# A change to a kernel

A Trainium2 kernel in raw Bass. Each change is traced through the code before it is run; then its result is given, and at the end why.

## The inputs

From the reference program:

~~~python
D_MODEL = 1024
BATCH = 1
SEQ = 256
DEPTH = 1
N_MIXERS = 4
CHUNK = 64
CONV_K = 5
PLE_DIM = 256
GDN_QK_HEADS = 8
GDN_V_HEADS = 16
GDN_HEAD_DIM = 128
GDN_KEY_WIDTH = GDN_QK_HEADS * GDN_HEAD_DIM
GDN_VAL_WIDTH = GDN_V_HEADS * GDN_HEAD_DIM
GDN_CONV_CH = 2 * GDN_KEY_WIDTH + GDN_VAL_WIDTH
GDN_IN = GDN_CONV_CH + GDN_VAL_WIDTH + 4 * GDN_V_HEADS
M2_D_INNER = 2 * D_MODEL
M2_HEAD_DIM = 64
M2_HEADS = M2_D_INNER // M2_HEAD_DIM
M2_GROUPS = 4
M2_HEADS_PER_GROUP = M2_HEADS // M2_GROUPS
M2_STATE = 128
M2_CONV_CH = M2_D_INNER + 2 * M2_GROUPS * M2_STATE
M2_IN = M2_D_INNER + M2_CONV_CH + 2 * M2_HEADS
HG_EXPAND = 128
HG_HEADS = D_MODEL // HG_EXPAND
HG_WIDTH = HG_HEADS * HG_EXPAND
HG_IN = 5 * HG_WIDTH
GLA_HEADS = 4
GLA_KEY_WIDTH = D_MODEL // 2
GLA_VAL_WIDTH = D_MODEL
GLA_K = GLA_KEY_WIDTH // GLA_HEADS
GLA_V = GLA_VAL_WIDTH // GLA_HEADS
GLA_GATE_RANK = 16
GLA_GATE_TEMP = 16.0
GLA_IN = 2 * GLA_KEY_WIDTH + 2 * GLA_VAL_WIDTH + 2 * GLA_GATE_RANK
def setup_inputs(seed=0):
    out = dict(first_inputs(seed))
    for name, value in second_inputs(seed + 1).items():
        if name != "x":
            out[name + "_2"] = value
    return out
def setup_inputs(seed=0):
    import zlib
    import numpy as np
    out = dict(_drawn_inputs(seed))
    spreads = {}
    factors = {'gdn_norm_w': 2.805,
     'moe_b_group': 8.0,
     'moe_b_router': 4.663,
     'e_norm_2': 2.729,
     'e_g_head_2': 4.725,
     'e_s_pool_2': 5.519,
     'o_norm_2': 3.845,
     'o_g_kv_2': 8.0,
     'o_g_q_2': 8.0,
     'o_g_k_2': 8.0}
    for name, (base, spread) in spreads.items():
        noise = np.random.default_rng([zlib.crc32(name.encode()), seed]).standard_normal(out[name].shape)
        drawn = base * np.exp(spread * noise) if base else spread * noise
        out[name] = jnp.asarray(drawn.astype(out[name].dtype))
    for name, factor in factors.items():
        out[name] = (out[name] * factor).astype(out[name].dtype)
    return out
~~~

## The kernel

This version passes the check below. Parts that the changes do not touch are left out, as marked.

~~~python
import numpy as np
import concourse.bass as bass
from concourse import mybir
F32 = mybir.dt.float32
ALU = mybir.AluOpType
ACT = mybir.ActivationFunctionType
AX, AXY = mybir.AxisListType.X, mybir.AxisListType.XY
P = 128
T = 256
NT = T // P
D = 1024
KT = D // P
UC = 256
# ... lines 14 to 16 left out
EXPERTS, TOPK, HID, GROUPS = 32, 2, 256, 4
# ... lines 18 to 23 left out
GRP = 4
# ... lines 25 to 28 left out
RING = (15, 14, 13, 12, 11, 10, 4, 5, 9, 8, 7, 6, 16, 17, 0, 1, 2, 3, 18, 19, 20, 21, 22, 23)
SEL = 64
BUCKETS, MAXDIST = 32, 128
ALPHA = 2.0 ** 0.25
BIG = 1e30
LEVELS = ((1,), (2, 4), (8, 16))
# ... lines 35 to 40 stand in the diff
U_GOUT = U_GDN + 3 * QKH
U_MOE = U_GOUT + 8
U_PE = U_MOE + 3 * EXPERTS
U_POOL = U_PE + 5
U_EIN = U_POOL + 1
# ... lines 46 to 55 left out
def runs(first, end):
    u = first
    while u < end:
        for size in (4, 2, 1):
            slots = sorted(RING[(u + e) % NSLOT] for e in range(size))
            low = slots[0]
            beside = slots == list(range(low, low + size)) and (low, size) != (18, 2)
# ... lines 63 to 66 left out
class Signal:
    def __init__(self, sem, base, step):
        self.sem, self.base, self.step, self.n = sem, base, step, 0
    def up(self):
        self.n += self.step
        return self.sem, self.step
# ... lines 73 to 75 left out
    def last(self):
        assert self.base + self.n > 0
        return self.sem, self.base + self.n
# ... lines 79 to 81 left out
    def of(self, engine, name, step=1):
# ... lines 83 to 93 left out
def constants():
# ... lines 95 to 131 left out
    flat = lambda g: {k: np.ascontiguousarray(v.reshape(P, -1).astype(np.float32)) for k, v in g.items()}
# ... lines 133 to 139 left out
class Build:
    def __init__(self, nc, ins, out):
        self.nc, self.ins, self.out = nc, ins, out
        self.signals = Signals(nc)
        self.multiplied = [Signal(nc.alloc_semaphore(f"slot{s}_multiplied"), 0, 1) for s in range(NSLOT)]
        self.arrived = [Signal(nc.alloc_semaphore(f"slot{s}_arrived"), 0, 16) for s in range(NSLOT)]
        self.landed = [[] for s in range(NSLOT)]
        self.stored = Signal(nc.alloc_semaphore("output_stored"), 0, 16)
        self.ps = nc.alloc_psum_tensor("ps", [P, 8, 512], F32)
        self.slots = nc.alloc_sbuf_tensor("slots", [P, 6, KT, UC], F32)
# ... lines 150 to 155 left out
        self.xt = nc.alloc_sbuf_tensor("xt", [P, KT, T], F32)
        self.rms = nc.alloc_sbuf_tensor("rms", [P, 16], F32)
        self.yt = nc.alloc_sbuf_tensor("yt", [P, 16, T], F32)
# ... lines 159 to 162 left out
        self.top = 0
# ... lines 164 to 178 left out
    def bank(self, b, n=512, at=0):
        return self.ps[:, b, at:at + n]
# ... lines 181 to 186 left out
    def slot(self, s):
        if s < 6:
            return self.slots[:, s]
        if s in (16, 17):
            return self.yt[:, (s - 16) * 8:(s - 15) * 8, :]
        if s == 19:
            return self.xt[:, :, :]
        if s > 19:
            return self.extra[:, s - 20]
        at = 0 if s == 18 else ARENA - (16 - s) * KT * UC
        return self.arena[:, at:at + KT * UC].rearrange("p (a b) -> p a b", a=KT)
# ... lines 198 to 200 left out
    def flat(self, s):
        return self.slot(s).rearrange("p a b -> p (a b)")
    def emptied(self, slot):
        if self.landed[slot]:
            self.nc.sync.wait_ge(*self.multiplied[slot](len(self.landed[slot])))
    def landing(self, slot):
        return self.landed[slot][self.multiplied[slot].n]
    def lands(self, *slots):
        up = self.arrived[slots[0]].up()
# ... lines 210 to 212 left out
    def fill(self, slot, unit):
        self.emptied(slot)
        self.nc.sync.dma_start(self.slot(slot), self.ins["wu"][unit]).then_inc(*self.lands(slot))
    def fill_run(self, run, name, n):
        low, size = min(run), len(run)
# ... lines 218 to 225 left out
        self.nc.sync.dma_start(all_of, self.ins[name][n]).then_inc(*self.lands(*range(low, low + size)))
    def project(self, lhs, units, halves, emptied=None, slots=(0, 1, 2, 3), base=0):
        M, groups, done = self.nc.tensor, 4 // halves, []
        for i in range(units // halves):
# ... lines 230 to 232 left out
            for h in range(halves):
                s = slots[(i * halves + h) % len(slots)]
                M.wait_ge(*self.landing(s))
# ... lines 236 to 244 left out
        M = self.nc.tensor
# ... lines 246 to 255 left out
        A, n = self.nc.scalar, len(banks)
# ... lines 257 to 266 left out
        al, g, new = self.alloc, Place(), self.signals.of
# ... lines 268 to 286 left out
        two_w, dm_at, rows = eight(), eight(), eight()
# ... lines 288 to 307 left out
        g.ac, g.mt, g.X, g.Y, g.V, g.T2 = (al(n, [P, 2, 4, 32]) for n in ("ac", "mt", "X", "Y", "V", "T2"))
# ... lines 309 to 313 left out
        HK = KT // 2
# ... lines 315 to 325 left out
        g.halves = (slice(0, H2), slice(H2, P))
# ... lines 327 to 387 left out
    def gdn_sync(self, g):
        SP, I = self.nc.sync, self.ins
# ... lines 390 to 392 left out
        first = I["wu"][U_GDN]
# ... lines 394 to 455 left out
    def gdn_tensor(self, g):
        M, c, bank, ps = self.nc.tensor, self.c, self.bank, self.ps
# ... lines 458 to 479 left out
        def z_product(p, m):
            HK, xt, b = KT // 2, self.xt, g.banks["z", p, m]
            one, two = self.slots[:, 2], self.slots[:, 4]
            t1, t2, t4 = g.z_mixes
# ... lines 484 to 658 left out
        def out_product(q, n):
            a, b = g.out_pairs[q]
            one, two, y, rows = self.slots[:, a], self.slots[:, b], self.yt, g.out_rows
            t1, t2, t4 = g.out_mixes
# ... lines 663 to 697 left out
        HK = KT // 2
# ... lines 699 to 702 left out
        for half in range(2):
# ... lines 704 to 739 left out
        for part in range(2):
# ... lines 741 to 832 left out
        for cg in range(4):
# ... lines 834 to 837 left out
        M, s = self.nc.tensor, OUT_SLOTS[1][cg]
# ... lines 839 to 852 left out
        A, bank, two, col, ps, hx = self.nc.scalar, self.bank, self.two, self.col, self.ps, g.halves
# ... lines 854 to 1114 left out
    def gdn_vector(self, g):
        V, bank, ps, hx, c = self.nc.vector, self.bank, self.ps, g.halves, self.c
        flat = lambda a: a.rearrange("p a b i -> p (a b i)")
        by_cc = lambda a: a.rearrange("p a b i -> p a (b i)")
        eights = lambda a: a.rearrange("p a b i -> p (a b) i")
        halves = lambda a: a.rearrange("p d v e -> p d (v e)")
# ... lines 1121 to 1143 left out
        def sums(h):
            V.wait_ge(*g.unit_sums(h + 1))
            both = bank(2, 4).rearrange("p (c z) -> p c z", c=2)
# ... lines 1147 to 1182 left out
        def products(h, k):
            V.wait_ge(*g.twos(2 * h + k))
            both = bank(4).rearrange("p (m z i) -> p m z i", z=2, i=32)
# ... lines 1186 to 1214 left out
        def out(h, n):
            V.wait_ge(*g.avs(2 * h + n + 1))
            o, src = g.o[h % 2], bank(5).rearrange("p (d n) -> p d n", d=2)
            both = lambda a: a.rearrange("p c v e -> p c (v e)")
# ... lines 1219 to 1235 left out
        HK = KT // 2
        def mix_z_rows():
            for half in range(2):
                V.wait_ge(*g.xt_in[half](1))
            y11, y12, y21, y22 = (self.xt[:, k:k + HK, t * P:(t + 1) * P] for t in range(NT) for k in (0, HK))
# ... lines 1241 to 1247 left out
        def mix_z(p, n):
            b11, b21, b12, b22 = (self.slots[:, s, k:k + HK] for s in (2, 4) for k in (0, HK))
            t1, t2, t4 = g.z_mixes
# ... lines 1251 to 1289 left out
        def mix_out_rows(n):
            y11, y12, y21, y22 = (self.yt[:, k:k + HK, t * P:(t + 1) * P] for t in range(NT) for k in (0, HK))
# ... lines 1292 to 1305 left out
        def mix_out(q, n):
            a, b = g.out_pairs[q]
            b11, b21, b12, b22 = (self.slots[:, s, k:k + HK] for s in (a, b) for k in (0, HK))
            t1, t2, t4 = g.out_mixes
# ... lines 1310 to 1328 left out
        def fold_out(q, n):
# ... lines 1330 to 1332 left out
            first, second, third = g.out_firsts[q], g.out_second, g.out_third
# ... lines 1334 to 1546 left out
    def moe(self):
        al, g, new = self.alloc, Place(), self.signals.of
        self.top = 0
        NG, FT = GROUPS + EXPERTS, HID // P
        g.rows = al("rows", [P, 2, D])
# ... lines 1552 to 1557 left out
        g.best, g.top = (al(n, [P, NT, EPG]) for n in ("best", "top"))
# ... lines 1559 to 1561 left out
        g.sg, g.hm = (al(n, [P, HID]) for n in ("sg", "hm"))
# ... lines 1563 to 1576 left out
        g.half = lambda b: self.bank(b).rearrange("p (k s) -> p k s", k=KT // 2)
        g.loaded, g.route_in = new("SP", "moe_inputs_in", 16), new("SP", "route_inputs_in", 16)
        (g.turned, g.raw_turned, g.folded, g.spread, g.routed, g.counted, g.spill_max, g.gathered_a, g.gathered, g.sw_turned,
         g.h_turned, g.downed, g.scattered) = (
            new("PE", n) for n in ("x_turned_in_banks", "raw_x_turned", "route_sums", "norm_rows_spread", "routed", "counted", "spill_max",
                                   "gathered_low",
                                   "gathered", "weights_turned", "hidden_turned", "down_product", "scattered"))
        g.below_top, g.below_exp = new("DVE", "below_top"), new("ACT", "below_top_exp")
        g.first_rows, g.first_rows_in = new("PE", "first_rows_multiplied"), new("SP", "first_rows_in", 16)
        g.half_scattered = [new("PE", f"last_step_scattered{b}") for b in range(2)]
        g.low_in, g.og_b = new("SP", "last_low_weights_in", 16), new("ACT", "last_high_out_kept")
        (g.var_ln, g.var_exp, g.group_exp, g.top_exp, g.raw_kept, g.scaled, g.xt_kept, g.xg_a, g.silu, g.swt_kept,
         g.ht_kept, g.og_a) = (
            new("ACT", n) for n in ("var_ln", "var_exp", "group_exp", "top_exp", "raw_x_kept", "rows_scaled", "xt_kept",
                                    "low_rows_kept",
                                    "gate_silu", "weights_kept", "hidden_kept", "low_out_kept"))
        (g.x_added, g.stats_made, g.wgb_made, g.nm_made, g.var, g.normed, g.step, g.shifted, g.top_gap, g.selected, g.spilled, g.sw_made,
         g.sb_made, g.xg_v, g.hm_made, g.og_v, g.centred, g.xt_kept_v) = (
            new("DVE", n) for n in ("x_added", "stats_made", "route_weights_folded", "mean_scaled", "variance", "x_normed", "vector_step", "logits_shifted", "top_gap",
                                    "selected", "any_spilled", "weights_placed", "rows_placed", "high_rows_kept",
                                    "hidden_made", "high_out_kept", "rows_centred", "high_xt_kept"))
        g.spill_in, g.spill_hidden, g.spill_turned, g.spill_downed, g.spill_over, g.spill_silu, g.spill_kept, \
            g.spill_made, g.spill_share, g.spill_x_turned, g.spill_x_kept = (
                Signal(self.nc.alloc_semaphore(n), 0, step) for n, step in (
                    ("spilled_weights_in", 16), ("spilled_products", 1), ("spilled_turned", 1),
# ... lines 1602 to 1607 stand in the diff
        self.moe_vector(g)
        for i in range(BRANCH_STEP + 1):
            self.hidden_tensor(g, i)
            self.hidden_scalar(g, i)
            self.hidden_vector(g, i)
# ... lines 1613 to 1642 left out
        self.normed, self.norm2 = g.normed, g
        self.embed()
    def moe_sync(self, g):
        SP, I = self.nc.sync, self.ins
# ... lines 1647 to 1659 left out
        for rows in (slice(0, KT // 2), slice(KT // 2, KT)):
            for u in range(NSLOT, NSLOT + GRP):
# ... lines 1662 to 1666 left out
                SP.dma_start(self.slot(s)[:, rows], I["wu"][U_MOE + u][:, rows]).then_inc(
# ... lines 1668 to 1670 left out
    def moe_sync_rest(self, g):
        SP, I = self.nc.sync, self.ins
        last = range(3 * EXPERTS - GRP, 3 * EXPERTS)
# ... lines 1674 to 1680 left out
        for b in range(2):
            for u in last:
                s = RING[u % NSLOT]
                part = lambda a: a.rearrange("p (f n) -> p f n", f=2)[:, :, b * 512:(b + 1) * 512]
                if b == 0:
                    SP.wait_ge(*self.multiplied[s](len(self.landed[s])))
                SP.dma_start(part(self.flat(s)), part(I["wu"][U_MOE + u].rearrange("p a b -> p (a b)"))).then_inc(
                    *(self.lands(s) if b else g.low_in.up()))
        self.fill(4, U_PE + 4)
        for cg, s in enumerate(GATE_SLOTS):
# ... lines 1691 to 1695 left out
    def moe_tensor(self, g):
        M, bank, c = self.nc.tensor, self.bank, self.c
        FT, NG = HID // P, GROUPS + EXPERTS
        def turn_raw(u):
            t, k0, n, b, added = g.raw_units[u]
            M.wait_ge(*g.x_added(added))
            if u > 1:
                M.wait_ge(*g.raw_kept(u - 1))
            for k in range(n):
                q = M.transpose(bank(b, P, k * P), self.x[:, t, (k0 + k) * P:(k0 + k + 1) * P], c["ident"])
            q.then_inc(*g.raw_turned.up())
        def route(u):
            t, k0, n, b, added = g.raw_units[u]
            M.wait_ge(*g.raw_kept(u + 1))
# ... lines 1710 to 1733 left out
        self.projected = [self.out_done(2), self.out_done(4)] + [
            self.multiplied[OUT_SLOTS[1][cg]].last() for cg in (1, 2, 3)]
# ... lines 1736 to 1751 left out
    def gather(self, g, i):
        M, bank = self.nc.tensor, self.bank
# ... lines 1754 to 1756 left out
        if i == 1:
            M.wait_ge(*g.normed(2))
# ... lines 1759 to 1766 left out
        M, bank, c, FT = self.nc.tensor, self.bank, self.c, HID // P
        for half in range(2):
# ... lines 1769 to 1803 left out
    def step_slots(self, i, j):
        slots = [RING[(12 * i + 4 * j + e) % NSLOT] for e in range(GRP)]
        for s in slots:
            self.nc.tensor.wait_ge(*self.landing(s))
        return slots
    def down(self, g, i):
        M, FT = self.nc.tensor, HID // P
        slots = self.step_slots(i, 2)
# ... lines 1812 to 1828 left out
        M = self.nc.tensor
# ... lines 1830 to 1837 left out
        M, FT, n = self.nc.tensor, HID // P, STEPS - 1
        slots = [RING[(12 * n + 8 + e) % NSLOT] for e in range(GRP)]
# ... lines 1840 to 1864 left out
        A = self.nc.scalar
# ... lines 1866 to 1896 left out
        A = self.nc.scalar
# ... lines 1898 to 1911 left out
        A = self.nc.scalar
# ... lines 1913 to 1916 left out
    def norm_tensor(self, g, row, t, banks):
        M = self.nc.tensor
        M.wait_ge(*g.centred(t + 1))
        for j in range(2):
            for k in range(4):
                q = M.transpose(self.bank(banks[j], P, k * P), self.x[:, t, (4 * j + k) * P:(4 * j + k + 1) * P],
                                self.c["ident"])
            q.then_inc(*g.turned.up())
    def norm_scalar(self, g, row, t):
        A, var = self.nc.scalar, g.stats[:, t, 25:26]
        n = 2 * row + t + 1
        A.wait_ge(*g.var(n))
        A.activation(var, var, ACT.Ln, bias=self.col(1)).then_inc(*g.var_ln.up())
        A.wait_ge(*g.var_ln(n))
        A.activation(var, var, ACT.Exp, scale=-0.5).then_inc(*g.var_exp.up())
    def norm_kept_scalar(self, g, row, t, bank):
        A = self.nc.scalar
# ... lines 1934 to 1940 left out
        V = self.nc.vector
# ... lines 1942 to 1948 left out
        V, st, x = self.nc.vector, g.stats, self.x[:, t]
# ... lines 1950 to 1952 left out
        V, x, w, b = self.nc.vector, self.x[:, t], g.rows[:, 0], g.rows[:, 1]
# ... lines 1954 to 1965 left out
        V, c, bank, m = self.nc.vector, self.c, self.bank, g.m
# ... lines 1967 to 2069 left out
    def hidden_vector(self, g, i):
        V, bank = self.nc.vector, self.bank
# ... lines 2072 to 2084 left out
        V.tensor_tensor(g.hm[:, :], g.sg[:, :], bank(2, HID, HID), ALU.mult).then_inc(*g.hm_made.up())
        if i + 1 < STEPS:
            V.wait_ge(*g.gathered(i + 2))
            V.tensor_copy(g.xg[:, 4:8], g.half(1)).then_inc(*g.xg_v.up())
    def high_out(self, g, i):
        V = self.nc.vector
# ... lines 2091 to 2105 left out
        M, FT, bank = self.nc.tensor, HID // P, self.bank
# ... lines 2107 to 2138 left out
    def spill_scalar(self, g):
        A, FT = self.nc.scalar, HID // P
        for j in range(KT // 2):
            A.wait_ge(*g.spill_x_turned(j + 1))
            A.activation(self.xt[:, 2 * j:2 * j + 2, :], self.two(j), ACT.Copy).then_inc(*g.spill_x_kept.up())
# ... lines 2144 to 2154 left out
        V = self.nc.vector
# ... lines 2156 to 2165 left out
    def moe_last_tensor(self, g):
        self.last_down(g)
        self.nc.tensor.wait_ge(*g.loaded(1))
        self.nc.tensor.wait_ge(*self.landing(4))
        self.embed_p(g, 2)
    def embed_p(self, g, cg):
        wp = self.flat(4).rearrange("p (f n) -> p f n", f=2)
        for t in range(NT):
            for f in range(2):
                q = self.nc.tensor.matmul(self.bank(cg, UC, t * UC), g.pt[:, f, t * P:(t + 1) * P],
                                          wp[:, f, cg * UC:(cg + 1) * UC], start=(f == 0), stop=(f == 1),
                                          skip_group_check=True)
        return q
    def moe_end_tensor(self, g):
# ... lines 2180 to 2182 left out
        self.nc.tensor.wait_ge(*g.xt_kept(1))
        self.nc.tensor.wait_ge(*g.xt_kept_v(1))
    def moe_end_scalar(self, g):
        A = self.nc.scalar
# ... lines 2187 to 2193 left out
    def moe_end_vector(self, g):
        V = self.nc.vector
        V.wait_ge(g.spill_over.sem, 1)
        st = g.stats
        def add(t, half):
            V.wait_ge(*g.half_scattered[half](t + 1))
            x = self.x[:, t, half * 512:(half + 1) * 512]
            V.scalar_tensor_tensor(x, x, ALPHA, self.bank(4 + 2 * t + half), ALU.mult, ALU.add).then_inc(*g.step.up())
            V.wait_ge(*g.step.last())
        def stats(t, half):
            V.bn_stats(st[:, t, 6 * half:6 * half + 6], self.x[:, t, half * 512:(half + 1) * 512]).then_inc(*g.step.up())
        def variance(t):
            V.wait_ge(*g.step.last())
# ... lines 2207 to 2211 left out
        stats(0, 1)
        variance(0)
        add(1, 1)
        self.norm_centre(g, 1, 0)
        stats(1, 1)
# ... lines 2217 to 2229 stand in the diff
            new("PE", "raw_x_turned_again"), new("ACT", "raw_x_kept_again"), new("ACT", "x_squared"))
        self.xe = self.yt[:, 0:KT, :]
        g.embedded_p = self.multiplied[4](self.multiplied[4].n + 1)
        self.embed_sync(g)
        self.embed_tensor(g)
        self.embed_scalar(g)
        self.embed_vector(g)
    def embed_sync(self, g):
        SP = self.nc.sync
# ... lines 2239 to 2274 stand in the diff
        for j in range(2):
            for t in range(NT):
                q = M.transpose(self.bank(c, P, j * T + t * P), self.x[:, t, (2 * c + j) * P:(2 * c + j + 1) * P],
                                self.c["ident"])
# ... lines 2279 to 2288 stand in the diff
            for k in (2 * c, 2 * c + 1):
                q = A.activation(self.xe[:, k, :], self.bank(c, T, k % 2 * T), ACT.Copy, scale=self.enorm[:, k:k + 1])
            q.then_inc(*self.raw_kept.up())
        def square(c):
            A.wait_ge(*self.embedded(c + 1))
# ... lines 2294 to 2323 stand in the diff
        g.late_at = al("late", [P, const_map("late")[1]])
        self.const_views("late", g.late_at)
        self.const_views("pool", self.slots[:, 4].rearrange("p a b -> p (a b)"))
        g.ecw, g.bif = al("ecw", [P, 16, 4]), al("bif", [P, 2 * AH])
        g.feat, g.st = al("feat", [P, FEATS]), al("st", [P, 4])
        self.even_feat, self.even_top = g.feat, self.top
        self.wki, self.rb = al("wki", [P, KT, P]), al("rb", [BUCKETS, CH])
        self.wkc = self.beside(22, UC + IH)
        self.top = self.even_top
# ... lines 2333 to 2342 left out
        HK = KT // 2
# ... lines 2344 to 2346 left out
        g.mixes = [[quarter(self.flat(20 + b)[:, 0:HK * UC]), quarter(self.flat(20 + b)[:, HK * UC:2 * HK * UC]),
                    quarter(raw[:, b * HK * UC:(b + 1) * HK * UC])] for b in range(2)]
        g.u1, g.u2, g.u3 = (g.pT[:, n, :] for n in range(3))
# ... lines 2350 to 2381 left out
    def even_sync(self, g):
        SP, I = self.nc.sync, self.ins
        SP.wait_ge(*self.embedded(4))
# ... lines 2385 to 2394 left out
        for s in (20, 21):
            SP.wait_ge(*self.multiplied[s].last())
# ... lines 2397 to 2403 left out
        for s in (22, 23):
            SP.wait_ge(*self.multiplied[s].last())
        SP.dma_start(self.wkc[:, :, :], I["w_kc"]).then_inc(*self.odd_in.up())
        for i, order in enumerate(((1, 3, 0, 2), (1, 3, 0, 2))):
            for s in order:
# ... lines 2409 to 2415 stand in the diff
                    M.wait_ge(*g.diag_made(1))
                    for t in range(NT):
# ... lines 2418 to 2423 stand in the diff
                M.wait_ge(*self.landing(s))
                for n in range(2):
                    for k in range(KT):
                        q = M.matmul(bank(s, T, T * n), self.slots[:, s, k, n * P:(n + 1) * P],
                                     self.xe[:, k, :], start=(k == 0), stop=(k == KT - 1), skip_group_check=True)
                q.then_inc(*self.multiplied[s].up())
                g.qk_done.append(self.multiplied[s].last())
# ... lines 2431 to 2433 left out
        for t in range(NT):
            for k in range(KT):
                q = M.matmul(bank(5 * t, UC + 2 * AH), self.xe[:, k, t * P:(t + 1) * P], g.wvg[:, k, :], start=(k == 0),
                             stop=(k == KT - 1), skip_group_check=True)
        q.then_inc(*g.values_gates.up())
        g.projected = [g.values_gates(1)] + self.project_on(g, 1, 1)
# ... lines 2440 to 2489 left out
        M.wait_ge(*self.landing(4))
        M.wait_ge(*self.landing(5))
# ... lines 2492 to 2534 left out
        HK = KT // 2
        into = {1: bank(0, UC), 2: bank(0, UC, UC), 6: bank(1, UC), 5: bank(2, UC), 3: bank(2, UC, UC),
                7: bank(3, UC), 4: bank(3, UC, UC)}
        def product(n, h, rows, weights):
            for k in range(HK):
                q = M.matmul(into[n], rows[:, k, :], weights[:, k, :], start=(h == 1 and k == 0 and n in (1, 5, 6, 7)),
                             stop=(h == 0 and k == HK - 1), skip_group_check=True)
            return q
# ... lines 2543 to 2548 left out
        def out_first_half(p):
# ... lines 2550 to 2556 left out
            product(1, h, y[:, 0:HK, 0:P], self.slots[:, a, 0:HK]).then_inc(*g.out_products.up())
# ... lines 2558 to 2565 left out
            product(7, h, s[:, 2], self.slots[:, b, 0:HK]).then_inc(*g.out_products.up())
# ... lines 2567 to 2570 left out
            product(2, h, y[:, HK:KT, 0:P], self.slots[:, a, HK:KT]).then_inc(*g.out_products.up())
            M.wait_ge(*g.out_mix(4 * u + 4))
            product(4, h, y[:, HK:KT, P:2 * P], t4).then_inc(*self.multiplied[a].up())
# ... lines 2574 to 2576 left out
            product(5, h, s[:, 0], t1).then_inc(*g.out_products.up())
# ... lines 2578 to 2581 left out
            product(6, h, s[:, 1], t2).then_inc(*g.out_products.up())
            M.wait_ge(*g.out_in[u][1])
            M.wait_ge(*g.out_rows_made(4))
            product(3, h, s[:, 3], self.slots[:, b, HK:KT]).then_inc(*self.multiplied[b].up())
            g.out_units.append([self.multiplied[s].last() for s in (a, b)])
        def out_second_half(p):
# ... lines 2588 to 2591 left out
            product(1, h, y[:, 0:HK, 0:P], self.slots[:, a, 0:HK]).then_inc(*g.out_products.up())
            M.wait_ge(*g.out_mix(4 * u + 3))
            M.wait_ge(*g.out_rows_made(6))
            product(6, h, s[:, 1], t2).then_inc(*g.out_products.up())
            M.wait_ge(*g.out_rows_made(7))
            product(7, h, s[:, 2], self.slots[:, b, 0:HK]).then_inc(*g.out_products.up())
            product(5, h, s[:, 0], t1).then_inc(*g.out_products.up())
            M.wait_ge(*g.za_kept(4))
            M.wait_ge(*g.out_first(p + 1))
            product(2, h, y[:, HK:KT, 0:P], self.slots[:, a, HK:KT]).then_inc(*g.out_products.up())
            M.wait_ge(*g.out_mix(4 * u + 4))
            M.wait_ge(*g.out_folds(9 * p + 2))
            product(4, h, y[:, HK:KT, P:2 * P], t4).then_inc(*self.multiplied[a].up())
# ... lines 2605 to 2607 left out
            product(3, h, s[:, 3], self.slots[:, b, HK:KT]).then_inc(*self.multiplied[b].up())
# ... lines 2609 to 2614 left out
        M = self.nc.tensor
# ... lines 2616 to 2621 left out
    def project_pair(self, g, p):
        M, xe, HK = self.nc.tensor, self.xe, KT // 2
        a, b = 2 * (p % 2), 2 * (p % 2) + 1
        first, second, third, fourth = (self.bank(n, UC) for n in range(4))
        t1, t2, t4 = g.mixes[p % 2]
        def product(into, rows, weights, more=False):
            for k in range(HK):
                q = M.matmul(into, rows[:, k, :], weights[:, k, :], start=(k == 0 and not more), stop=(k == HK - 1),
                             skip_group_check=True)
            return q
# ... lines 2632 to 2635 left out
        product(first, xe[:, 0:HK, 0:P], self.slots[:, a, 0:HK]).then_inc(*g.pair_products.up())
# ... lines 2637 to 2640 left out
        product(second, g.rows_mixed[:, 1], t2).then_inc(*g.pair_products.up())
# ... lines 2642 to 2644 left out
        product(fourth, g.rows_mixed[:, 2], self.slots[:, b, 0:HK]).then_inc(*g.pair_products.up())
        if p > 0:
            M.wait_ge(*g.folds(5 * p))
        product(third, g.rows_mixed[:, 0], t1).then_inc(*g.pair_products.up())
        M.wait_ge(*g.first_kept(p + 1))
        product(first, xe[:, HK:KT, 0:P], self.slots[:, a, HK:KT], more=True).then_inc(*g.pair_products.up())
# ... lines 2651 to 2658 left out
        M, done = self.nc.tensor, []
# ... lines 2660 to 2672 left out
        A, bank = self.nc.scalar, self.bank
        r = self.rms[:, 8:8 + NT]
        A.wait_ge(*g.sums_made(1))
        A.activation(r, r, ACT.Ln, scale=1.0 / D, bias=self.col(0)).then_inc(*g.st_ln.up())
        A.wait_ge(*g.st_ln(1))
        A.activation(r, r, ACT.Exp, scale=-0.5).then_inc(*g.st_exp.up())
# ... lines 2679 to 2696 left out
        for cg in range(1, 4):
# ... lines 2698 to 2762 left out
        for cg in range(4):
# ... lines 2764 to 2776 left out
    def even_vector(self, g):
        V, c, bank = self.nc.vector, self.c, self.bank
# ... lines 2779 to 2820 left out
        HK, xe, mixed = KT // 2, self.xe, g.rows_mixed
# ... lines 2822 to 2828 left out
        def mix_weights(p):
            a, b = 2 * (p % 2), 2 * (p % 2) + 1
            b11, b21, b12, b22 = (self.slots[:, s, k:k + HK] for s in (a, b) for k in (0, HK))
            t1, t2, t4 = g.mixes[p % 2]
# ... lines 2833 to 2845 left out
        def fold(p, n):
# ... lines 2847 to 2909 left out
        def mix_out(u, n):
            h = 1 - u % 2
            b11, b21, b12, b22 = (self.slots[:, s, k:k + HK] for s in (h, 2 + h) for k in (0, HK))
            t1, t2, t4 = g.mixes[u % 2]
# ... lines 2914 to 2926 left out
        def mix_rows(h, n):
            y, s = self.yt[:, h * KT:(h + 1) * KT], g.out_rows[h]
            y11, y12, y21, y22 = (y[:, k:k + HK, t * P:(t + 1) * P] for t in range(NT) for k in (0, HK))
# ... lines 2930 to 2998 left out
    def odd(self):
        al, g, new = self.alloc, Place(), self.signals.of
        self.top = 0
        g.late_at = al("late", [P, const_map("late")[1]])
        self.const_views("late", g.late_at)
        self.top, g.feat = self.even_top, self.even_feat
# ... lines 3005 to 3051 left out
        HK = KT // 2
        flat, quarter = (lambda a: a.rearrange("p a b -> p (a b)")), (lambda a: a.rearrange("p (k n) -> p k n", k=HK))
        g.out_rows = self.xt[:, :, :].rearrange("p a b -> p (a b)").rearrange("p (s k i) -> p s k i", s=4, k=HK)
        halves = [quarter(flat(a)[:, n * HK * UC:(n + 1) * HK * UC])
# ... lines 3056 to 3079 left out
    def odd_sync(self, g):
        SP, I = self.nc.sync, self.ins
# ... lines 3082 to 3092 left out
    def odd_tensor(self, g):
        M, c, bank = self.nc.tensor, self.c, self.bank
# ... lines 3095 to 3097 left out
        for cg in range(4):
# ... lines 3099 to 3158 left out
        def gates(part):
            u, n, k0 = part // 4, part % 4 // 2, 4 * (part % 2)
            if part % 4 == 0:
                M.wait_ge(*self.landing(u))
                M.wait_ge(*(g.expand_kept(4), g.expand_kept(4), g.z_kept(2), g.out_made(1))[u])
            for k in range(k0, k0 + 4):
                q = M.matmul(bank(g.z_banks[u], T, n * T), self.slots[:, u, k, n * P:(n + 1) * P], self.xt[:, k, :],
                             start=(n == 0 and k == 0), stop=(k == KT - 1), skip_group_check=True)
            if part % 4 == 3:
                q.then_inc(*self.multiplied[u].up())
                g.z_done.append(self.multiplied[u].last())
# ... lines 3170 to 3218 left out
        def out_product(q, n):
            a, b = 2 * q, 2 * q + 1
            one, two, y, rows = self.slots[:, a], self.slots[:, b], g.ot, g.out_rows
            t1, t2, t4 = g.out_mixes[q]
# ... lines 3223 to 3258 left out
        HK = KT // 2
# ... lines 3260 to 3303 left out
        A, bank = self.nc.scalar, self.bank
        r = self.rms[:, 8:8 + NT]
        A.wait_ge(*g.sums_made(1))
        A.activation(r, r, ACT.Ln, scale=1.0 / D, bias=self.col(0)).then_inc(*g.st_ln.up())
        A.wait_ge(*g.st_ln(1))
        A.activation(r, r, ACT.Exp, scale=-0.5).then_inc(*g.st_exp.up())
# ... lines 3310 to 3401 left out
        A.activation(qn, qn, ACT.Exp, scale=-0.5).then_inc(*g.q_exp.up())
# ... lines 3403 to 3413 left out
    def odd_vector(self, g):
        V, c, bank = self.nc.vector, self.c, self.bank
# ... lines 3416 to 3494 left out
        part = lambda a, t, half: a[:, 4 * half:4 * half + 4, t * P:(t + 1) * P]
# ... lines 3496 to 3504 left out
        def gate(half, b):
            z = part(g.zt, 1, half)
            V.wait_ge(*g.z_made(2 * half + 2))
            V.wait_ge(*g.shares_spread(half + 1))
            V.tensor_tensor(z, z, self.four(b), ALU.mult).then_inc(*g.gate_made.up())
        HK = KT // 2
        def mix_out(q, n):
            b11, b21, b12, b22 = (self.slots[:, s, k:k + HK] for s in (2 * q, 2 * q + 1) for k in (0, HK))
            t1, t2, t4 = g.out_mixes[q]
# ... lines 3514 to 3528 left out
        def mix_rows(n):
            y11, y12, y21, y22 = (g.ot[:, k:k + HK, t * P:(t + 1) * P] for t in range(NT) for k in (0, HK))
# ... lines 3531 to 3545 left out
        def fold_out(q, n):
# ... lines 3547 to 3549 left out
            first, second, third = g.out_firsts[q], g.out_second, g.out_third
# ... lines 3551 to 3628 left out
def layout(I):
    A = {}
# ... lines 3631 to 3640 left out
    halves = lambda w: pack_units(w).transpose(1, 0, 2, 3, 4).reshape(-1, P, KT, UC)
# ... lines 3642 to 3687 left out
    A["xt"] = ktile(np.ascontiguousarray(I["x"][0].T))
    return A
KEEP = ["x", "gdn_a_log", "gdn_dt_bias", "gdn_norm_w", "ln_g", "ln_b", "e_b_if_2", "rel_bias_2"]
def arrays_of(inputs):
    I = {k: np.asarray(v) for k, v in inputs.items()}
    A = layout(I)
    for k in KEEP:
        A[k] = I[k]
# ... lines 3696 to 3705 left out
    A = arrays_of(inputs)
# ... lines 3707 to 3711 left out
~~~

## The check

Each version is built for the chip and then run in the instruction-level simulator with its race detector on. The run must end, and the outputs must be finite and agree with the reference within bounds. A version can fail by a data race, a semaphore race, a deadlock, NaN or inf, wrong values, a read of memory that it has not written, or a refusal by the build. The simulator fills memory that was never written with NaN and refuses most reads of bytes that still belong to an earlier tile.

## Change 1, to the kernel above

~~~diff
--- before.py
+++ after.py
@@ -35,6 +35,9 @@
 NSLOT = 24
 SCRATCH = 1024
 GATE_SLOTS = (15, 14, 13, 12)
+GATE_ORDER = ((0, 1), (0, 2), (1, 1), (1, 2), (0, 4), (0, 7), (0, 6), (0, 5), (1, 4), (1, 7), (0, 3), (1, 6), (1, 5), (1, 3))
+FOLD_ORDER = ((0, "11"), (1, "11"), (0, "u2"), (0, "u3"), (0, "21"), (0, "22"), (0, "12"),
+              (1, "u2"), (1, "u3"), (1, "21"), (1, "22"), (1, "12"))
 TAKEN = -2.0 ** 126
 ARENA = 27500
 U_GDN = 0
@@ -1602,6 +1605,19 @@
                     ("spilled_downed", 1), ("spilled_over", 1), ("spilled_silu", 1), ("spilled_kept", 1),
                     ("spilled_made", 1), ("spilled_share", 1), ("spilled_x_turned", 1), ("spilled_x_kept", 1)))
         self.enorm_in = new("SP", "even_norm_in", 16)
+        HK = KT // 2
+        halves = [self.flat(s)[:, n * HK * UC:(n + 1) * HK * UC].rearrange("p (k n) -> p k n", k=HK)
+                  for s in (11, 10, 9) for n in range(2)]
+        g.gate_mixes = (halves[0:3], halves[3:6])
+        g.gate_rows = self.flat(8).rearrange("p (s k i) -> p s k i", s=4, k=HK)
+        g.gate_sums = [[self.flat(7)[:, (3 * q + n) * UC:(3 * q + n + 1) * UC] for n in range(3)] for q in range(2)]
+        g.gate_products, g.gate_first = new("PE", "gate_products"), new("ACT", "gate_first_kept")
+        g.gate_mix, g.gate_rows_made, g.gate_folds = (
+            new("DVE", n) for n in ("gate_weights_mixed", "gate_rows_mixed", "gates_folded"))
+        g.gate_last = new("DVE", "last_gate_sum")
+        g.gated_sums = self.flat(6).rearrange("p (c t n) -> p c t n", c=4, t=NT)
+        g.gate_product = lambda q, m: g.gate_products(GATE_ORDER.index((q, m)) + 1)
+        g.gate_fold = lambda q, n: g.gate_folds(FOLD_ORDER.index((q, n)) + 1)
         self.moe_sync(g)
         self.moe_tensor(g)
         self.moe_scalar(g)
@@ -2217,13 +2233,89 @@
         variance(1)
         self.norm_kept_vector(g, 1, 0, 5)
         self.norm_centre(g, 1, 1)
+        for n in (1, 2, 4):
+            self.mix_gates(g, 0, n)
         self.norm_kept_vector(g, 1, 1, 7)
+        self.mix_gate_rows(g)
+        self.mix_gates(g, 0, 3)
+        self.fold_gates(g, 0, "11")
+        for n in (1, 2, 4, 3):
+            self.mix_gates(g, 1, n)
+        self.fold_gates(g, 1, "11")
         for t in range(NT):
             self.norm_rows(g, 1, t)
+    def mix_gates(self, g, q, n):
+        V, HK = self.nc.vector, KT // 2
+        a, b = GATE_SLOTS[2 * q:2 * q + 2]
+        b11, b21, b12, b22 = (self.slot(s)[:, k:k + HK] for s in (a, b) for k in (0, HK))
+        t1, t2, t4 = g.gate_mixes[q]
+        if n == 1:
+            for s in ((11, 10) if q == 0 else (9,)):
+                V.wait_ge(*self.multiplied[s].last())
+            V.wait_ge(*self.landing(a))
+            V.wait_ge(*self.landing(b))
+            o = V.tensor_tensor(t1, b12, b11, ALU.subtract)
+        elif n == 2:
+            V.wait_ge(*g.gate_mix(4 * q + 1))
+            o = V.tensor_tensor(t2, b22, t1, ALU.subtract)
+        elif n == 4:
+            V.wait_ge(*g.gate_mix(4 * q + 2))
+            o = V.tensor_tensor(t4, b21, t2, ALU.subtract)
+        else:
+            o = V.tensor_tensor(b12, b22, b12, ALU.subtract)
+        o.then_inc(*g.gate_mix.up())
+    def mix_gate_rows(self, g):
+        V, HK, rows = self.nc.vector, KT // 2, g.gate_rows
+        y11, y12, y21, y22 = (self.xt[:, k:k + HK, t * P:(t + 1) * P] for t in range(NT) for k in (0, HK))
+        V.wait_ge(*self.multiplied[8].last())
+        V.wait_ge(*g.xt_kept(2))
+        V.tensor_tensor(rows[:, 2], y11, y21, ALU.subtract).then_inc(*g.gate_rows_made.up())
+        V.wait_ge(*g.xt_kept_v(2))
+        V.tensor_tensor(rows[:, 0], y21, y22, ALU.add).then_inc(*g.gate_rows_made.up())
+        V.wait_ge(*g.gate_rows_made(2))
+        V.tensor_tensor(rows[:, 1], rows[:, 0], y11, ALU.subtract).then_inc(*g.gate_rows_made.up())
+        V.wait_ge(*g.gate_rows_made(3))
+        V.tensor_tensor(rows[:, 3], y12, rows[:, 1], ALU.subtract).then_inc(*g.gate_rows_made.up())
+    def gate_half(self, q, m):
+        b, half = {(0, 1): (4, 0), (0, 2): (4, 1), (1, 1): (5, 0), (1, 2): (5, 1), (0, 4): (6, 0), (0, 7): (6, 1),
+                   (0, 6): (7, 0), (0, 5): (7, 1), (0, 3): (7, 1), (1, 4): (4, 0), (1, 7): (4, 1), (1, 6): (5, 0),
+                   (1, 5): (6, 0), (1, 3): (4, 0)}[q, m]
+        return self.bank(b, UC, half * UC)
+    def fold_gates(self, g, q, n):
+        V, (u1, u2, u3), part = self.nc.vector, g.gate_sums[q], lambda m: self.gate_half(q, m)
+        low, high = g.gated_sums[:, 2 * q], g.gated_sums[:, 2 * q + 1]
+        if n == "11":
+            V.wait_ge(*g.gate_first(q + 1))
+            V.wait_ge(*g.gate_product(q, 2))
+            o = V.tensor_tensor(low[:, 0], u1, part(2), ALU.add)
+        elif n == "u2":
+            V.wait_ge(*g.gate_product(q, 5 if q == 0 else 6))
+            o = V.tensor_tensor(u2, u1, part(6), ALU.add)
+        elif n == "u3":
+            V.wait_ge(*g.gate_product(q, 7))
+            V.wait_ge(*g.gate_fold(q, "u2"))
+            o = V.tensor_tensor(u3, u2, part(7), ALU.add)
+        elif n == "21":
+            V.wait_ge(*g.gate_product(q, 4))
+            V.wait_ge(*g.gate_fold(q, "u3"))
+            o = V.tensor_tensor(low[:, 1], u3, part(4), ALU.add)
+        elif n == "22":
+            V.wait_ge(*g.gate_product(q, 5))
+            o = V.tensor_tensor(high[:, 1], u3, part(5), ALU.add)
+            if q == 1:
+                o.then_inc(*g.gate_folds.up())
+                o = V.tensor_tensor(u2, u2, part(5), ALU.add)
+                o.then_inc(*g.gate_last.up())
+                return
+        else:
+            V.wait_ge(*g.gate_product(q, 3))
+            if q == 1:
+                V.wait_ge(*g.gate_last(1))
+            o = V.tensor_tensor(high[:, 0], u2, part(3), ALU.add)
+        o.then_inc(*g.gate_folds.up())
     def embed(self):
         al, g, new = self.alloc, Place(), self.signals.of
-        self.top = 4352
-        g.sg = al("sg", [P, 4, NT, UC])
+        g.sg = self.norm2.gated_sums
         g.gates = new("ACT", "gates_made")
         g.gated, self.embedded = (new("DVE", n) for n in ("embedding_gated", "embedding_added"))
         self.raw_turned, self.raw_kept, self.squared = (
@@ -2239,36 +2331,70 @@
         for s in range(4):
             self.fill(s, U_EIN + s)
     def embed_tensor(self, g):
-        M, n2 = self.nc.tensor, self.norm2
-        for t in range(NT):
-            for cg, s in enumerate(GATE_SLOTS):
-                if t == 0:
-                    M.wait_ge(*self.landing(s))
-                if (t, cg) == (0, 2):
+        M, n2, HK, xt = self.nc.tensor, self.norm2, KT // 2, self.xt
+        def product(q, m):
+            a, b = (self.slot(s) for s in GATE_SLOTS[2 * q:2 * q + 2])
+            t1, t2, t4 = n2.gate_mixes[q]
+            rows = n2.gate_rows
+            if m == 1:
+                M.wait_ge(*self.landing(GATE_SLOTS[2 * q]))
+            elif m == 4:
+                if q == 0:
                     M.wait_ge(*n2.xt_kept(2))
                     M.wait_ge(*n2.xt_kept_v(2))
-                for k in range(KT):
-                    q = M.matmul(self.bank(4 + cg, UC, t * UC), self.xt[:, k, t * P:(t + 1) * P], self.slot(s)[:, k, :],
-                                 start=(t == 0 and k == 0), stop=(k == KT - 1), skip_group_check=True)
-                if t == 1:
-                    q.then_inc(*self.multiplied[s].up())
-                    for c in {2: (0,), 3: (1, 2)}.get(cg, ()):
-                        self.turn_raw(c)
-                if (t, cg) == (0, 0):
-                    self.norm_tensor(n2, 1, 1, (6, 7))
-                    self.embed_p(n2, 3).then_inc(*self.multiplied[4].up())
-        g.projected = [self.multiplied[s].last() for s in GATE_SLOTS]
-        M.wait_ge(*self.landing(0))
-        for c in range(4):
-            M.wait_ge(*self.raw_kept(c + 1))
+                else:
+                    M.wait_ge(*n2.gate_fold(0, "11"))
+                M.wait_ge(*n2.gate_mix(4 * q + 3))
+            elif m == 7:
+                M.wait_ge(*n2.gate_rows_made(1))
+                M.wait_ge(*n2.gate_mix(4 * q + 4))
+            elif m == 6:
+                M.wait_ge(*n2.gate_rows_made(3))
+                if q == 1:
+                    M.wait_ge(*n2.gate_fold(1, "11"))
+            elif m == 5:
+                if q == 1:
+                    M.wait_ge(*n2.gate_fold(0, "21"))
+            elif m == 3:
+                M.wait_ge(*n2.gate_rows_made(4))
+                M.wait_ge(*n2.gate_fold(0, "22") if q == 0 else n2.gate_fold(1, "21"))
+            x, w = {1: (xt[:, 0:HK, 0:P], a[:, 0:HK]), 2: (xt[:, HK:KT, 0:P], a[:, HK:KT]),
+                    4: (xt[:, HK:KT, P:2 * P], t4), 7: (rows[:, 2], b[:, 0:HK]), 6: (rows[:, 1], t2),
+                    5: (rows[:, 0], t1), 3: (rows[:, 3], b[:, HK:KT])}[m]
+            first = m in (1, 4, 6) or (q, m) in ((1, 5), (1, 3))
+            for k in range(HK):
+                o = M.matmul(self.gate_half(q, m), x[:, k, :], w[:, k, :], start=(first and k == 0),
+                             stop=(k == HK - 1), skip_group_check=True)
+            o.then_inc(*n2.gate_products.up())
+        for n, (q, m) in enumerate(GATE_ORDER):
+            product(q, m)
+            if (q, m) == (0, 2):
+                self.norm_tensor(n2, 1, 1, (6, 7))
+                self.embed_p(n2, 3).then_inc(*self.multiplied[4].up())
+            elif (q, m) == (1, 6):
+                self.turn_raw(0)
+            elif (q, m) == (1, 5):
+                self.turn_raw(1)
+        def part(s, c):
+            M.wait_ge(*self.raw_kept(max(c, s) + 1))
             for n in range(2):
                 for k in (2 * c, 2 * c + 1):
-                    q = M.matmul(self.bank(0, T, T * n), self.slots[:, 0, k, n * P:(n + 1) * P], self.xe[:, k, :],
+                    o = M.matmul(self.bank(s, T, T * n), self.slots[:, s, k, n * P:(n + 1) * P], self.xe[:, k, :],
                                  start=(n == 0 and k == 0), stop=(k == KT - 1), skip_group_check=True)
-            if c == 0:
-                self.turn_raw(3)
-        q.then_inc(*self.multiplied[0].up())
-        self.first_unit = self.multiplied[0].last()
+            if c == 3:
+                o.then_inc(*self.multiplied[s].up())
+        for s in range(2):
+            M.wait_ge(*self.landing(s))
+        part(0, 0)
+        self.turn_raw(2)
+        part(0, 1)
+        part(1, 0)
+        self.turn_raw(3)
+        part(1, 1)
+        for c in (2, 3):
+            for s in range(2):
+                part(s, c)
+        self.first_units = [self.multiplied[s].last() for s in range(2)]
     def turn_raw(self, c):
         M = self.nc.tensor
         M.wait_ge(*self.embedded(c + 1))
@@ -2279,10 +2405,13 @@
         q.then_inc(*self.raw_turned.up())
     def embed_scalar(self, g):
         A = self.nc.scalar
-        def gate(cg):
-            A.wait_ge(*g.projected[cg])
-            A.activation(g.sg[:, cg], self.bank(4 + cg).rearrange("p (t n) -> p t n", t=NT), ACT.Sigmoid).then_inc(
-                *g.gates.up())
+        n2 = self.norm2
+        def first(q):
+            A.wait_ge(*n2.gate_product(q, 2))
+            A.activation(n2.gate_sums[q][0], self.gate_half(q, 1), ACT.Copy).then_inc(*n2.gate_first.up())
+        def gate(cg, fold, rows):
+            A.wait_ge(*n2.gate_fold(cg // 2, fold))
+            A.activation(g.sg[:, cg, rows], g.sg[:, cg, rows], ACT.Sigmoid).then_inc(*g.gates.up())
         def keep(c):
             A.wait_ge(*self.enorm_in(1))
             A.wait_ge(*self.raw_turned(c + 1))
@@ -2294,30 +2423,46 @@
             for t in range(NT):
                 A.activation(g.sg[:, c, t], self.x[:, t, c * UC:(c + 1) * UC], ACT.Square,
                              accum_out=self.rms[:, 4 * t + c:4 * t + c + 1]).then_inc(*self.squared.up())
-        for cg in range(3):
-            gate(cg)
+        both = slice(0, NT)
+        first(0)
+        first(1)
+        gate(0, "21", both)
+        gate(1, "12", both)
         keep(0)
+        gate(2, "21", both)
+        keep(1)
+        gate(3, "22", slice(1, 2))
+        gate(3, "12", slice(0, 1))
+        keep(2)
         square(0)
-        gate(3)
-        keep(1)
-        keep(2)
         square(1)
         keep(3)
         A.preload_act_table_set("natural_log_exp_and_others")
         square(2)
         square(3)
     def embed_vector(self, g):
-        V = self.nc.vector
-        for cg in range(4):
-            V.wait_ge(*g.embedded_p)
-            V.wait_ge(*g.gates(cg + 1))
-            if cg == 0:
-                V.wait_ge(*self.normed(4))
-            V.tensor_tensor(g.sg[:, cg], g.sg[:, cg], self.bank(cg).rearrange("p (t n) -> p t n", t=NT),
-                            ALU.mult).then_inc(*g.gated.up())
-            V.wait_ge(*g.gated(cg + 1))
-            xc = self.x[:, :, cg * UC:(cg + 1) * UC]
-            V.tensor_tensor(xc, xc, g.sg[:, cg], ALU.add).then_inc(*self.embedded.up())
+        V, n2 = self.nc.vector, self.norm2
+        def embedded(n, cg, rows):
+            V.wait_ge(*g.gates(n))
+            o, p = g.sg[:, cg, rows], self.bank(cg).rearrange("p (t n) -> p t n", t=NT)[:, rows]
+            V.tensor_tensor(o, o, p, ALU.mult).then_inc(*g.gated.up())
+            V.wait_ge(*g.gated(n))
+            xc = self.x[:, rows, cg * UC:(cg + 1) * UC]
+            return V.tensor_tensor(xc, xc, o, ALU.add)
+        both = slice(0, NT)
+        for n in ("u2", "u3", "21", "22"):
+            self.fold_gates(n2, 0, n)
+        V.wait_ge(*g.embedded_p)
+        V.wait_ge(*self.normed(4))
+        embedded(1, 0, both).then_inc(*self.embedded.up())
+        self.fold_gates(n2, 0, "12")
+        embedded(2, 1, both).then_inc(*self.embedded.up())
+        for n in ("u2", "u3", "21", "22"):
+            self.fold_gates(n2, 1, n)
+        embedded(3, 2, both).then_inc(*self.embedded.up())
+        embedded(4, 3, slice(1, 2))
+        self.fold_gates(n2, 1, "12")
+        embedded(5, 3, slice(0, 1)).then_inc(*self.embedded.up())
     def even(self):
         al, g, new = self.alloc, Place(), self.signals.of
         self.top = 0
@@ -2409,7 +2554,7 @@
                 self.fill(s, U_EOUT + 4 + 4 * i + s)
     def even_tensor(self, g):
         M, c, bank = self.nc.tensor, self.c, self.bank
-        g.qk_done = [self.first_unit]
+        g.qk_done = list(self.first_units)
         for i in range(2):
             for s in range(4):
                 if (i, s) == (0, 0):
@@ -2418,6 +2563,7 @@
                         q = M.matmul(bank(5, P, t * P), c["ones"], g.diag[:, t], start=True, stop=True,
                                      skip_group_check=True)
                     q.then_inc(*g.r_spread.up())
+                if (i, s) in ((0, 0), (0, 1)):
                     continue
                 if i > 0:
                     M.wait_ge(*g.raw_made(s + 1))
~~~

### Trace

**Step 1. The hunks.**
- Constants: `GATE_ORDER` (14 products) and `FOLD_ORDER` (12 sums).
- `moe`: views over slots 11, 10, 9 (`gate_mixes`), 8 (`gate_rows`), 7 (`gate_sums`) and 6 (`gated_sums`), plus signals `gate_products`, `gate_first`, `gate_mix`, `gate_rows_made`, `gate_folds`, `gate_last`.
- `moe_end_vector`: weight mixes, row mixes and the two "11" folds among the norm work.
- New methods `mix_gates`, `mix_gate_rows`, `gate_half` (banks 4 to 7 in halves), `fold_gates`.
- `embed`: `g.sg` moves from arena 4352 to slot 6.
- `embed_tensor`: seven products per pair of gate slots; units 0 and 1 of the next projection early, in banks 0 and 1; `multiplied[15..12].up()` goes.
- `embed_scalar`, `embed_vector`: five gate steps instead of four; `embedded` still rises four times.
- `even_tensor`: (0,0) and (0,1) skipped, `qk_done` starts with two entries.

**Step 2. Algebra.** Is it a correct seven-product scheme? t1=b12−b11, t2=b22−t1, t4=b21−t2, and b12 becomes b22−b12. Rows: S1=y21+y22, S2=S1−y11, S3=y11−y21, S4=y12−S2. Then C11=P1+P2, u2=P1+P6, u3=u2+P7, C21=u3+P4 (t4 has the flipped sign, so plus), C22=u3+P5, C12=u2+P5+P3. For q=0, P3 shares half (7,1) with P5 and is not `first`, so it accumulates, and "12" adds u2 to P5+P3. For q=1, `u2, u2, part(5)` adds P5 and P3 stands alone. Both are right, and low/high go to cg 2q and 2q+1.

**Step 3. Accumulate bits.** The Trainium skill's PSUM page says a starting matmul clears the bits of its whole bank and leaves the data.
- Bank 4: (0,1) starts, (0,2) overwrites cleared columns; later (1,4) starts, (1,7) follows; (1,3) starts again.
- Bank 5: (1,1) and (1,2), then (1,6) starts.
- Bank 6: (0,4) starts, (0,7) follows; (1,5) starts.
- Bank 7: (0,6) starts, (0,5) overwrites, (0,3) adds.

No open sum has its bits cleared midway: the start of (1,3) comes after every read of bank 4 that matters, by `gate_fold(1, "21")`.

**Step 4. Bank reuse and collisions.** Fold numbers: 0/11=1, 1/11=2, 0/u2..22=3..6, 0/12=7, 1/u2=8, u3=9, 21=10, 22=11, 12=12. The emitted DVE order is the same.
- (1,4) into bank 4 waits fold 1, which itself waits `gate_first(1)`, so ACT and DVE are both out.
- (1,6) into bank 5 waits fold 2, likewise after `gate_first(2)`.
- (0,4) waits `xt_kept(2)` and `xt_kept_v(2)`, so the transposes in banks 6 and 7 have been read.
- DVE's u2 for q=0 reads bank 7 only after product 8, (0,5), the bank's last write for then; (0,3) waits fold 6.
- (1,5) into bank 6 waits fold 5; u3's read came earlier on DVE.
- (1,3) waits fold 10.
- q=1 u2 reads bank 5 after product 12; "22" reads bank 6 after 13; "12" reads bank 4 after 14.

No PE write meets a reader in one bank.

**Step 5. The mixed operands.** `gate_mix` counts 1, 2, 3, 4 for n=1, 2, 4, 3, then 5 to 8. m=4 waits 4q+3, m=7 waits 4q+4, and later m=6 and m=5 inherit this in PE order. n=3 overwrites b12 after n=1 read it, since n=2 waited for n=1. PE reads of b[0:HK] occur only in m=7. Rows: y21 and y11 need `xt_kept(2)`, y22 and y12 `xt_kept_v(2)`; both stand before use. (0,1) reads only t=0 of xt, covered by `xt_kept(1)` and `xt_kept_v(1)` in `moe_end_tensor`.

**Step 6. Are slots 6 to 11 free?** 96 units over 24 slots: units 72..83 sit on RING[0..11], so slots 11, 10, 9, 8, 7, 6 last hold units 76, 77, 80..83. Slots 11, 10, 9 and 8 are guarded by `multiplied[...].last()`. Slots 7 and 6 have no own wait. Their first writes are ACT's `first(0)` after product 2, and the "11" fold after that. The TensorE page says matmuls complete in program order, so every expert matmul is finished by product 2. Closed. Spilled weights are placed in hidden lines, but `V.wait_ge(g.spill_over.sem, 1)` precedes the mixes. Sizes: three 256-wide sums twice is 1536 of 2048; rows 4·4·128=2048.

**Step 7. Removed increments.** Who needs `multiplied[15..12]`? Only `g.projected` in `gate`, now gone; visible later fills take slots 0 to 3. `landing(a)` on DVE needs the gate fill emitted before `moe_end_vector`; that call order is in omitted lines.

**Step 8. Deadlock.** DVE: mixes, `norm_kept_vector(1,1)` (PE transposes follow (0,2), which needs no mix), rows, fold 1 (ACT `first(0)`), mixes 5..8, fold 2, norm rows, folds 3..6, embedded 1 (ACT gate 1 on fold 5), fold 7 on product 11, embedded 2. PE before product 11 needs mix 8, rows 4 and folds up to 6. Then (1,6), `turn_raw(0)` on embedded 1, (1,5), `turn_raw(1)` on embedded 2, (1,3) on fold 10. Fold 10 needs product 12 only. Fold 11 needs product 13, issued before `turn_raw(1)`. ACT: `keep(0)` follows gate 2, `keep(1)` follows gate 3; gate 5 waits fold 12, which follows gate 4's use. No cycle.

**Step 9. The early units.** `part(1,0)` writes bank 1 and waits `raw_kept(2)`, so `keep(1)` has read it; `part(0,0)` waits `raw_kept(1)`. Each c waits c+1 for xe. `turn_raw(2)` waits embedded 3, `turn_raw(3)` embedded 4. ACT reaches `keep(2)` and `keep(3)` with only those waits. In the even loop, (0,1) skips the product that `part(1, ·)` made, with matching bank and `first_units` order. The r_spread write to bank 5 follows `raw_kept(4)`, behind embedded 4.

**Step 10. The unincremented add.** `embedded(4, 3, slice(1, 2))` drops its result. `embedded` then rises on a later DVE instruction, after a `gated(5)` wait; the VectorE queue is strict FIFO per the skill's PSUM page. The two halves write different rows of x. Closed on that basis.

**Step 11. `g.sg` in slot 6.** The squares write `g.sg[:, c, t]` after `embedded`, now at arena 7020..9068 rather than 4352..6400. `even_sync` starts its loads at `embedded(4)`, so could a load land there while square(2) or (3) writes? The addresses and waits are in omitted lines; the printed lines do not show an overlap. PE reads of slots 8 to 15 end by product 14, before embedded 4.

**Step 12. Operands.** Each fold takes one PSUM and one SBUF input. Mixes are SBUF only, all starting at partition 0.

**Step 13. Weighing.** No printed line fails. The riskiest new access is the reuse of banks 4 and 6 for q=1, closed by `n2.gate_fold(0, "11")` and `n2.gate_fold(0, "21")`. What remains open is the square output in slot 6 against unseen even loads, a possible race only. The forecast is a pass.

Verdict before the run: it passes the check (chance of passing: 80 in 100).

### Result

The version passed the check. It also gave the right result on a Trainium2 chip.

## Why change 1 passed

A near version failed with a data race:

~~~text
PsumBankConflict: PSUM bank conflict (core 0): Activation READ(ps) and the earlier PE WRITE(ps) both use PSUM bank 5, partitions 0-31, and nothing orders them: the earlier instruction is PE instruction #3570 and engine Activation is only synchronized with PE instructions through #3566.
Prior Instruction I-8727 :  PE Matmult out=[dt.float32@ps_set+2816:[[4096, 128], [1, 256]]] in=[dt.float32@arena_set+23148:[[27500, 128], [1, 256]], dt.float32@xt_set+1792:[[2048, 128], [1, 128]]] start_tensor_calc=False stop_tensor_calc=True tile_size=(128, 128) tile_position=(0, 0)  update:S[queries_met]++1
[cut]
~~~

From that version to this one (the hunks that bear on the fault; 4 others are left out):

~~~diff
--- before.py
+++ after.py
@@ -2405,5 +2408,5 @@
         n2 = self.norm2
         def first(q):
-            A.wait_ge(*n2.gate_product(q, 1))
+            A.wait_ge(*n2.gate_product(q, 2))
             A.activation(n2.gate_sums[q][0], self.gate_half(q, 1), ACT.Copy).then_inc(*n2.gate_first.up())
         def gate(cg, fold, rows):
~~~

The easiest place to break is ScalarE's copy in `first(q)`. It reads only (q,1), but `gate_half` puts (q,2) in the other half of the same bank: (0,1) and (0,2) in bank 4, (1,1) and (1,2) in bank 5. The line that keeps it right is `A.wait_ge(*n2.gate_product(q, 2))`.

The near version waited on `gate_product(q, 1)`. Its message names the prior write `ps_set+2816`, and 2816 = 5·512 + 256: the second half of bank 5, which is (1,2). The operands agree: arena 23148 is slot 13 (21356) plus 7·256, and xt 1792 is k = 7 of the first row tile, so this is the last matmul of (1,2). ScalarE was ordered only through #3566, four matmuls before #3570, which is one product of HK = 4. The reader is likely `first(1)`, since its address is cut.

The deciding rule is the PSUM page's, and the message applies it: two engines on one bank and quadrant must be ordered, even at disjoint columns. Now the copy follows the pair's last write. The next writers, (1,4) in bank 4 and (1,6) in bank 5, wait for `gate_fold(0, "11")` and `gate_fold(1, "11")`, which follow the copies.

The trace in hindsight. The forecast was right. Step 4 decided it, but for ScalarE's copies it covers later writers only: "No PE write meets a reader in one bank" came without testing `first(q)` against (q,2), the pair that failed in the near version. The conclusion holds.

Step 8, "Fold 10 needs product 12 only": it also waits for product 9 and fold 9, which waits for product 10. PE order supplies both products, and fold 9 comes earlier on VectorE. Step 9, "with only those waits": before `keep(2)` ScalarE also passes gates on folds 11 and 12, and the squares wait on `embedded`. No cycle follows.

Steps 6, 7 and 11 rested partly on left-out lines. Step 10 rested on queue order: the later VectorE increments, of `gated` and `embedded`, cover the add that has none. The simulator pass reports no race for the squares in slot 6 or for that add; the separate chip run gave the right result.

To carry over. When two matmul products share a PSUM bank and quadrant, check that a ScalarE or VectorE read of one half waits for the last earlier matmul writing either half, and that the bank's next writer, of either half, waits for that read.
